# A change to a kernel

A Trainium2 kernel in raw Bass. Each change is traced through the code before it is run; then its result is given, and at the end why.

## The inputs

From the reference program:

~~~python
D_MODEL = 1024
BATCH = 1
SEQ = 512
DEPTH = 2
CHUNK = 64
N_META = 16
N_A_LAYERS = DEPTH // 2
N_B_LAYERS = DEPTH - N_A_LAYERS
CONV_W = 3
HEAD_DIM = 64
N_HEADS = D_MODEL // (2 * HEAD_DIM)
ROT_DIM = HEAD_DIM // 4
ROPE_THETA = 500000.0
Q_BLOCK = 128
N_GROUPS = 4
EXPERTS_PER_GROUP = 8
N_EXPERTS = N_GROUPS * EXPERTS_PER_GROUP
TOP_K = 2
D_EXPERT = 512
ROW_BLOCK = 128
EPS = 1e-6
kernel_name = "yoco_shortconv_diffattn_hiermoe"
_drawn_inputs = setup_inputs
def setup_inputs(seed: int = 0) -> dict:
    key = jax.random.key(seed)
    ks = jax.random.split(key, 24)
    d, f, e = D_MODEL, D_EXPERT, N_EXPERTS
    nrm = lambda k, shp, s: jax.random.normal(k, shp, jnp.float32) * s
    gain = lambda k, shp: 1.0 + 0.02 * jax.random.normal(k, shp, jnp.float32)
    return {
        "x": jax.random.normal(ks[0], (BATCH, SEQ, d), jnp.float32),
        "meta_tokens": nrm(ks[1], (N_META, d), 1.0),
        "a_norm": gain(ks[2], (N_A_LAYERS, d)),
        "a_w_in": nrm(ks[3], (N_A_LAYERS, d, 3 * d), d ** -0.5),
        "a_conv": nrm(ks[4], (N_A_LAYERS, CONV_W, d), CONV_W ** -0.5),
        "a_w_out": nrm(ks[5], (N_A_LAYERS, d, d), d ** -0.5),
        "kv_norm": gain(ks[6], (d,)),
        "w_kv": nrm(ks[7], (d, 2 * d), d ** -0.5),
        "b_norm": gain(ks[8], (N_B_LAYERS, d)),
        "b_w_q": nrm(ks[9], (N_B_LAYERS, d, d), d ** -0.5),
        "b_lambda": nrm(ks[10], (N_B_LAYERS, 4, HEAD_DIM), 0.1),
        "b_subln": gain(ks[11], (N_B_LAYERS, 2 * HEAD_DIM)),
        "b_w_out": nrm(ks[12], (N_B_LAYERS, d, d), d ** -0.5),
        "ffn_norm": gain(ks[13], (DEPTH, d)),
        "r_group": nrm(ks[14], (DEPTH, d, N_GROUPS), d ** -0.5),
        "r_group_b": nrm(ks[15], (DEPTH, N_GROUPS), 0.01),
        "r_expert": nrm(ks[16], (DEPTH, d, e), d ** -0.5),
        "r_expert_b": nrm(ks[17], (DEPTH, e), 0.01),
        "e_gate": nrm(ks[18], (DEPTH, e, d, f), d ** -0.5),
        "e_up": nrm(ks[19], (DEPTH, e, d, f), d ** -0.5),
        "e_down": nrm(ks[20], (DEPTH, e, f, d), f ** -0.5),
        "final_norm": gain(ks[21], (d,)),
    }
def setup_inputs(seed=0):
    import zlib
    import numpy as np
    out = dict(_drawn_inputs(seed))
    spreads = {}
    factors = {'b_norm': 3.684,
     'b_subln': 4.117,
     'r_group_b': 8.0,
     'r_expert_b': 3.019,
     'final_norm': 2.749}
    for name, (base, spread) in spreads.items():
        noise = np.random.default_rng([zlib.crc32(name.encode()), seed]).standard_normal(out[name].shape)
        drawn = base * np.exp(spread * noise) if base else spread * noise
        out[name] = __import__('jax').numpy.asarray(drawn.astype(out[name].dtype))
    for name, factor in factors.items():
        out[name] = (out[name] * factor).astype(out[name].dtype)
    return out
~~~

## The kernel

This version passes the check below. Parts that the changes do not touch are left out, as marked.

~~~python
import math
from contextlib import ExitStack
import concourse.bass as bass
from concourse import mybir
F32 = mybir.dt.float32
F32R = mybir.dt.float32r
U32 = mybir.dt.uint32
I32 = mybir.dt.int32
ALU = mybir.AluOpType
ACT = mybir.ActivationFunctionType
AX = mybir.AxisListType.X
P = 128
D = 1024
KC = D // P
SEQ, META = 512, 16
NX = SEQ // P
LEN = SEQ + META
HALF = LEN // 2
W = 512
FE = 512
FC = FE // P
G, EPG = 4, 8
E = G * EPG
HD, NH = 64, 8
ROT = HD // 4
EPS = 1e-6
LAM_INIT = 0.8 - 0.6 * math.exp(-0.3)
C = 64
NBLK = -(-LEN // C)
SPREAD = 1024
EMPTY = 4 * SPREAD
DH = D // 2
LOW_AT = 32
MAXMORE = 16
MORE_STEPS = 2 * MAXMORE + 4
RING = 6
LEAD = (0, 3, 6, 9)
EARLY = 5
UNIT = KC * W
U_IN, U_AOUT = 0, 6
U_MOE0 = U_AOUT + 4
U_KVQ = U_MOE0 + 3 * (E - len(LEAD))
U_QT = U_KVQ + 12
U_BOUT = U_QT + 1
U_MOE1 = U_BOUT + 4
U_MOE = (U_MOE0, U_MOE1)
ORDER = ("gate", "up", "down")
assert all((U_MOE[l] + 3 * u) % RING < RING - 1 for l in range(2) for u in range(2))
QUARTERS = 4
S_IN, S_AOUT = 0, 3 * KC
S_KVQ = S_AOUT + 2 * QUARTERS
S_BOUT = S_KVQ + 6 * QUARTERS
T_OUT, T_KVQ, T_BOUT = NX + 1, 2 * (NX + 1), 3 * (NX + 1)
PAIRS = E // 2
CONST = {}
# ... lines 56 to 60 left out
NCONST = _at
def rows(t):
    return P if t < NX else META
def cols(t):
    return (META + t * P, META + (t + 1) * P) if t < NX else (0, META)
class Tally:
    def __init__(self, eng, sem):
        self.eng, self.sem, self.n = eng, sem, 0
    def order(self, ins):
        ins.then_inc(self.sem, 1)
        self.n += 1
        self.eng.wait_ge(self.sem, self.n)
def build(nc, x, meta_tokens, a_norm, a_w_in, a_conv, a_w_out, kv_norm, w_kv, b_norm, b_w_q, b_lambda, b_subln,
          b_w_out, ffn_norm, r_group, r_group_b, r_expert, r_expert_b, e_gate, e_up, e_down, final_norm, table, out):
    with ExitStack() as ctx:
        def sb(name, shape, dt=F32):
            return ctx.enter_context(nc.sbuf_tensor(name, shape, dt))
        def sem(name):
            return ctx.enter_context(nc.semaphore(name))
        hn_dram = [nc.dram_tensor(f"hn_rows{l}", [(LEN, SEQ)[l], D], F32).ap() for l in range(2)]
        y_dram = [nc.dram_tensor(f"expert_rows{l}", [2 * SPREAD, D], F32).ap() for l in range(2)]
        hn_halves = [a.rearrange("r (a n) -> (r a) n", a=2) for a in hn_dram]
        y_halves = [a.rearrange("r (a n) -> (r a) n", a=2) for a in y_dram]
        with ExitStack() as names:
            parts = [names.enter_context(nc.sbuf_tensor(f"parts{i}", [P, n], F32R))
# ... lines 86 to 88 left out
        act17 = sb("act17", [P, KC * LEN])
        arena = sb("arena", [P, 2 * KC * LEN + (NX + 1) * D])
        h = sb("h", [P, NX + 1, D])
        nat = sb("nat", [P, 2, D])
# ... lines 93 to 99 left out
        rbias = sb("rbias", [P, 2, G + E])
# ... lines 101 to 103 left out
        rstd = sb("rstd", [P, 8])
# ... lines 105 to 115 left out
        actT = act17[:, :].rearrange("p (k n) -> p k n", k=KC)
# ... lines 117 to 122 left out
        logit = act17[:, 0:180].rearrange("p (t n) -> p t n", t=NX + 1)
# ... lines 124 to 127 left out
        before = act17[:, 1024:1216].rearrange("p (c n) -> p c n", n=E)
# ... lines 129 to 136 left out
        V = arena[:, KC * LEN:KC * LEN + 5 * D].rearrange("p (t n) -> p t n", n=D)
# ... lines 138 to 166 left out
        def y_in(t, k):
            if t == NX and k == 1:
                return square[0:META, :]
            return arena[0:rows(t), (2 * t + k) * D:(2 * t + k + 1) * D]
        def cst(name, r=P):
            a, n = CONST[name]
            return const[0:r, a:a + n]
        ident = cst("ident")
        ps = ctx.enter_context(nc.psum_tensor("ps", [P, 8, W], F32))
        flat = ps[:, :, :].rearrange("p b n -> p (b n)")
# ... lines 177 to 184 left out
        dve_step, act_step = sem("dve_step"), sem("act_step")
        params_ready, conv_turned, conv_ready = sem("params_ready"), sem("conv_turned"), sem("conv_ready")
        w_high_ready, w_low_ready = sem("w_high_ready"), sem("w_low_ready")
        act_high_ready, act_low_ready = sem("act_high_ready"), sem("act_low_ready")
        lam_ready, lam_exp = sem("lam_ready"), sem("lam_exp")
        squared = sem("squared")
        scaled = sem("scaled")
        rstd_ready = sem("rstd_ready")
        turned = [sem(f"turned{n}") for n in range(4)]
        turned_out = [sem(f"turned_out{n}") for n in range(4)]
        in_done, c_copied, u_taken, b_taken = sem("in_done"), sem("c_copied"), sem("u_taken"), sem("b_taken")
        out_done = sem("out_done")
        mixed = sem("mixed")
        logits_done = sem("logits_done")
        hn_stored = [[sem(f"hn_stored{l}{b}") for b in range(2)] for l in range(2)]
        shifted, exped = sem("shifted"), sem("exped")
        members, ranked = sem("members"), sem("ranked")
        placed, more_known = sem("placed"), sem("more_known")
        hidden_ready, hidden_turned = sem("hidden_ready"), sem("hidden_turned")
        tabled, rows_ready = sem("tabled"), sem("rows_ready")
        gathered = [[sem(f"gathered{l}{b}") for b in range(2)] for l in range(2)]
# ... lines 206 to 233 left out
        N_PARAM = 17
        def tiles_of(layer):
            return NX + 1 if layer == 0 else NX
        A_OUT_AT = {KC - 3: (0,), KC - 2: (1,), KC - 1: (2, 3)}
        SPLIT_ORDER = [0, 1]
# ... lines 239 to 241 left out
        SPLITS = {i: n + 1 for n, i in enumerate(SPLIT_ORDER)}
        B_OUT_AT = {n: S_BOUT + i for i, n in enumerate((1, 3, 5, 7, 9, 11, 13, 15))}
        JOBS = ([("k", f, t) for f in range(2) for t in range(NX + 1)]
                + [("v", f, t) for f in range(2) for t in range(NX + 1)]
                + [("q", f, t) for f in range(2) for t in range(NX)])
        LATE = NX - 2
        SPLIT_AFTER = {5 * u + q: S_KVQ + (u + 1) * QUARTERS + q for u in range(5) for q in range(QUARTERS)}
        META_JOBS = [p for p, j in enumerate(JOBS) if j[2] == NX]
        ROT_JOBS = [p for p, j in enumerate(JOBS) if j[0] != "v"]
        STEPS = [(i, hh) for i in range(NX) for hh in range(NH)]
        def keys(i):
            return META + P * (i + 1)
        def o_turned_at(i, a):
            return ps[:, 5 if i < LATE else 2 * (i - LATE) + a, :]
        prob_sum = small[:, 40:64].rearrange("p (b n) -> p b n", n=8)[:, 0:3:2, :]
        def score_view(n):
            i = STEPS[n][0]
            if i < NX - 1:
                return ps[:, 2 * (n % 2):2 * (n % 2) + 2, 0:keys(i)]
            return flat[:, 0:4 * W].rearrange("p (c n) -> p c n", c=2)[:, :, 0:keys(i)]
        MADE = {m + 1 for m in range(U_AOUT, U_MOE0, 2)} | {m + 1 for m in range(U_KVQ, U_QT, 2)} | {m + 1 for m in range(U_BOUT, U_MOE1, 2)} | {U_QT}
        def landing(n):
            return 16 * sum(m not in MADE for m in range(n % RING, n + 1, RING))
        def landed(eng, n):
            eng.wait_ge(ring_landed[n % RING], landing(n))
        def weight_piece(i):
            if i < S_AOUT:
                j, s = divmod(i, 3)
                n = U_IN + 3 * (j // 4) + s
                at = lambda ap: chunks(ap)[:, :, (j % 4) * P:(j % 4 + 1) * P]
                return at(ring[:, n % RING, :]), at(ring_parts[n % RING][:, :]), w_high[:, i % 2], n, None
            base, first = (U_AOUT, S_AOUT) if i < S_KVQ else (U_KVQ, S_KVQ) if i < S_BOUT else (U_BOUT, S_BOUT)
            f, q = divmod(i - first, QUARTERS)
            n = base + 2 * f
            a, b = q * UNIT // QUARTERS, (q + 1) * UNIT // QUARTERS
            return ring[:, n % RING, a:b], ring_parts[n % RING][:, a:b], ring_parts[(n + 1) % RING][:, a:b], n, n + 1
        def row_gain(i, k):
            f, q = divmod(i - S_KVQ, QUARTERS)
            return gain[:, 2 if f < 4 else 4, 2 * q + k:2 * q + k + 1]
        def turned_rows(t):
            return flat[:, t % 2 * KC * P:(t % 2 + 1) * KC * P].rearrange("p (k n) -> p k n", k=KC)
        def act_tile(i):
            group, t = divmod(i, NX + 1)
            a, b = cols(t)
            if group == 3:
                a, b = t * P, (t + 1) * P
            src = (actT, actT2, turned_rows(t), actT)[group]
            src = src[:, :, 0:rows(t)] if group == 2 else src[:, :, a:b]
            high = (front_high, front_high, third_part, front_high)[group][:, :, a:b]
            low = (act17_low, third_part, act17_low, act17_low)[group][:, :, a:b]
            if t == NX and group in (1, 2):
                high, low = packed[:, :, 0:META], packed[:, :, LOW_AT:]
            return src, high, low
        def ring_turn(ex):
            return ex - sum(e < ex for e in LEAD)
        def expert_unit(layer, q, u, part, early):
            n = U_MOE[layer] + 3 * ring_turn(2 * (q if early else EARLY) + u) + ORDER.index(part)
            return n % RING, landing(n) + (0 if early else 16 * (q - EARLY))
        def halved(ap):
            return ap.rearrange("p (a q c) -> p q a c", a=2, c=KC // 2)
        def turned_from(k):
            return k // (KC // 2) * DH + k % (KC // 2)
        def ring_uses(layer, q, u, early):
            if early:
                return U_MOE[layer] + 3 * ring_turn(2 * q + u)
            return q * 6 + (U_MOE[layer] + 3 * (u - len(LEAD)))
        def lead_done(layer, ex):
            return 2 * (len(LEAD) * layer + LEAD.index(ex))
        def lead_landing(layer, ex):
            return 32 * ((len(LEAD) + 1) * layer + 1 + LEAD.index(ex) + (ex > 0))
        def bcast(ap, n, at):
            return ap.unsqueeze(at).to_broadcast([*ap.shape[:at], n, *ap.shape[at:]])
        def load_more(eng, layer):
            eng.wait_ge(more_known, layer + 1)
            return eng.value_load(n_more_i[0:1, 0:1], min_val=0, max_val=MAXMORE)
        @block.sync
        def _(sp):
            free_at = {}
            def unit(n, src, **k):
                if n >= RING:
                    sp.wait_ge(unit_used, free_at[n % RING])
                free_at[n % RING] = n + 1
                sp.dma_start(ring[:, n % RING, :].rearrange("p (k n) -> p k n", **k), src).then_inc(ring_landed[n % RING], 16)
            def split_unit(n, src):
                unit(n, src, k=KC)
                free_at[(n + 1) % RING] = n + 2
# ... lines 328 to 330 left out
            for t in range(1, NX):
                sp.dma_start(h[:, t, :], x[0, t * P:(t + 1) * P, :]).then_inc(x_landed[t], 16)
            sp.dma_start(h[0:META, NX, :], meta_tokens).then_inc(x_landed[NX], 16)
            w_in = a_w_in[0].rearrange("(p k) n -> p k n", k=KC)
            for f in range(2):
# ... lines 336 to 340 left out
            for f in range(2):
                split_unit(U_AOUT + 2 * f, w_o[:, :, f * W:(f + 1) * W])
            def expert_load(layer, part, ex, dst, landing, piece=slice(0, UNIT)):
                w = {"gate": e_gate, "up": e_up, "down": e_down}[part][layer, ex].rearrange("o a b -> (o a) b")
                sp.dma_start(dst[:, piece], w.rearrange("(p k) n -> p (k n)", k=FC if part == "down" else KC)[:, piece]).then_inc(landing, 16)
            def experts(layer):
                done = {"gate": 2, "up": 2, "down": 3}
                def load(ex, u, part, wait):
                    n = U_MOE[layer] + 3 * u + ORDER.index(part)
                    sp.wait_ge(unit_used, free_at[n % RING] if wait is None else wait)
                    expert_load(layer, part, bass.ds(ex, 1), ring[:, n % RING, :], ring_landed[n % RING])
                    free_at[n % RING] = U_MOE[layer] + 3 * (E - len(LEAD) - 2 + u) + done[part]
# ... lines 353 to 368 left out
                def pair(q):
                    for u in range(2):
                        for part in ORDER:
                            load(q * 2 + u, u, part, q * 6 + (U_MOE[layer] + 3 * (u - len(LEAD) - 2) + done[part]))
# ... lines 373 to 427 left out
        def _(pool):
            def alone():
                pool.sem_inc(passed, 1)
# ... lines 431 to 434 left out
            for l in range(2):
                a = l * KC * (G + E)
                pool.dma_start(stage[:, a:a + KC * G], r_group[l].rearrange("(p k) n -> p (k n)", k=KC)).then_inc(param_landed, 16)
                pool.dma_start(stage[:, a + KC * G:a + KC * (G + E)], r_expert[l].rearrange("(p k) n -> p (k n)", k=KC)).then_inc(param_landed, 16)
                pool.dma_start(rbias[:, l, 0:G], r_group_b[l].partition_broadcast(P)).then_inc(param_landed, 16)
                pool.dma_start(rbias[:, l, G:], r_expert_b[l].partition_broadcast(P)).then_inc(param_landed, 16)
            pool.dma_start(stage_conv, a_conv[0].rearrange("w (j p) -> (w j) p", p=P)).then_inc(param_landed, 16)
            pool.dma_start(subln[:, :], b_subln[0].rearrange("(p o) -> p o", o=1)).then_inc(param_landed, 16)
# ... lines 443 to 448 left out
            def root_heads(i):
                pool.wait_ge(heads_meaned, i + 1)
                nc.gpsimd.tensor_tensor(small[:, 32:40], small[:, 24:32], cst("minus_half"), ALU.pow).then_inc(heads_rooted, 1)
                pool.wait_ge(heads_rooted, i + 1)
            def moe(layer):
                nt = tiles_of(layer)
                for t in range(nt):
                    pool.wait_ge(scaled, 5 * (1 + layer) + t + 1)
                    pool.dma_start(hn_dram[layer][t * P:t * P + rows(t), :], nat[0:rows(t), t % 2, :]).then_inc(hn_stored[layer][t % 2], 16)
                for b in range(2):
                    pool.wait_ge(hn_stored[layer][b], 16 * ((nt + 1 - b) // 2))
                pool.wait_ge(rows_ready, 2 * (layer + 1))
                def gather(b, column, n):
                    nc.gpsimd.tensor_copy(src_now[:, b:b + 1], src_row[:, bass.ds(column, 1)]).then_inc(index_set[layer], 1)
                    pool.wait_ge(index_set[layer], n + 1)
                    alone()
                    pool.indirect_dma_start(nat[:, b, 0:DH], None, hn_halves[layer], bass.IndirectOffsetOnAxis(src_now[:, b:b + 1], 0),
                                            bounds_check=2 * (LEN, SEQ)[layer] - 1, oob_is_err=False).then_inc(gathered[layer][b], 16)
# ... lines 467 to 518 left out
        def _(act):
            step = Tally(act, act_step)
            def root_mean_square(phase, t):
                r = rows(t)
                step.order(nc.scalar.activation(nat[0:r, t % 2, :], h[0:r, t, :], ACT.Square, scale=1.0 / math.sqrt(D),
                                                accum_out=ssq[0:r, t:t + 1]))
                nc.scalar.activation(ssq[0:r, t:t + 1], ssq[0:r, t:t + 1], ACT.Sqrt, bias=cst("eps", r)).then_inc(squared, 1)
            def norm_tile(phase, t):
                measure_tile(phase, t)
                scale_tile(phase, t)
            def measure_tile(phase, t):
                if t >= 2:
                    if phase != 2:
                        act.wait_ge(turned[phase], t - 1)
                    if phase in (1, 3):
                        act.wait_ge(hn_stored[(phase - 1) // 2][t % 2], 16 * (t // 2))
                root_mean_square(phase, t)
            def scale_tile(phase, t):
                r = rows(t)
                act.wait_ge(rstd_ready, 5 * phase + t + 1)
                nc.scalar.activation(halved(nat[0:r, t % 2, :]), h[0:r, t, :].rearrange("p (q a c) -> p q a c", a=2, c=KC // 2), ACT.Copy,
                                     scale=rstd[0:r, t:t + 1]).then_inc(scaled, 1)
            def weight_high(i):
                src, _, high, n, n_high = weight_piece(i)
# ... lines 543 to 555 left out
            def act_high(i):
                group, t = divmod(i, NX + 1)
                if group == 0:
                    act.wait_ge(turned_out[0], t + 1)
                elif group == 1:
                    act.wait_ge(b_taken, KC)
# ... lines 562 to 566 left out
                if t == NX and group in (1, 2):
                    src, high = bcast(src, 2, 2), packed[:, :, 0:LOW_AT].rearrange("p k (a n) -> p k a n", a=2)
                nc.scalar.copy(high, src).then_inc(act_high_ready, 1)
            act.wait_ge(const_landed, 32)
            for t in range(NX + 1):
# ... lines 572 to 595 left out
            def moe(layer):
                for t in range(tiles_of(layer)):
                    if t + 1 < tiles_of(layer):
                        act_high((T_OUT, T_BOUT)[layer] + t + 1)
                    act.wait_ge(mixed, (NX + 1) * layer + t + 1)
                    norm_tile(1 + 2 * layer, t)
                for k in range(2):
# ... lines 603 to 646 left out
            for p, (kind, f, t) in enumerate(JOBS):
# ... lines 648 to 658 left out
                if p <= NX:
                    act.wait_ge(rstd_ready, 5 * 2 + t + 1)
                nc.scalar.activation(dst, ps[0:r, 4 + p % 4, :], ACT.Copy, scale=rstd[0:r, t:t + 1]).then_inc(proj_copied, 1)
                if p in SPLIT_AFTER:
                    weight_high(SPLIT_AFTER[p])
            def copy_aT(n):
                i = STEPS[n][0]
                act.wait_ge(a_turned, n + 1)
                if n >= 2:
                    act.wait_ge(av_done, n - 1)
                nc.scalar.copy(probT[n % 2][:, 0:(i + 2) * P], flat[:, 4 * W:4 * W + (i + 2) * P]).then_inc(aT_copied, 1)
            def copy_o(i):
                act.wait_ge(av_done, NH * (i + 1))
                if i >= 2:
                    act.wait_ge(o_turned, 2 * (i - 1))
                nc.scalar.copy(nat[:, i % 2, :], flat[:, 6 * W:8 * W]).then_inc(o_copied, 1)
                act.wait_ge(o_copied, i + 1)
                if i == 0:
                    act.wait_ge(rot_turned, len(ROT_JOBS))
                if i >= 1:
                    act.wait_ge(o_ready, i)
                nc.scalar.activation(square, nat[:, i % 2, :], ACT.Square).then_inc(o_squared, 1)
            for n, (i, hh) in enumerate(STEPS):
                if n >= NH and n % NH == 3:
# ... lines 683 to 699 left out
                act.wait_ge(combined[1], t + 1)
                if t >= 2:
                    act.wait_ge(act_step, step.n)
                root_mean_square(4, t)
        @block.tensor
        def _(pe):
            mm = nc.tensor.matmul
            def turn(phase, t):
                r = rows(t)
                pe.wait_ge(scaled, 5 * (phase - (phase == 3)) + t + 1)
                if t >= 1:
                    pe.wait_ge(turned_out[phase], t)
                for k in range(KC):
                    last = nc.tensor.transpose(flat[:, k * P:k * P + r], nat[0:r, t % 2, turned_from(k):(k // (KC // 2) + 1) * DH:KC // 2], ident[0:r, 0:r])
                last.then_inc(turned[phase], 1)
            pe.wait_ge(const_landed, 32)
            for t in range(NX + 1):
                turn(0, t)
            pe.wait_ge(act_low_ready, NX + 1)
            for j in range(KC):
                for s in range(3):
                    g = 3 * j + s
                    if g == 2:
                        pe.wait_ge(param_landed, 16 * N_PARAM)
                        nc.tensor.transpose(ps[:, 7, 0:3 * KC], stage_conv, ident[0:3 * KC, 0:3 * KC]).then_inc(conv_turned, 1)
                    if g == 3:
                        pe.wait_ge(conv_ready, 1)
# ... lines 727 to 738 left out
                    if j % 4 == 3:
                        pe.wait_ge(in_done, g + 1)
                        pe.sem_inc(unit_used, 1)
            def meta_product(bank, n):
                w_low, w_high = (chunks(ring_parts[m % RING][:, :]) for m in (n, n + 1))
                for k in range(KC):
                    if k:
                        mm(ps[0:META, bank, :], packed[:, k, 0:META], w_low[:, k, :], start=False, stop=False)
                    last = mm(ps[0:LOW_AT + META, bank, :], packed[:, k, :], w_high[:, k, :], start=(k == 0), stop=(k == KC - 1))
                    if not k:
                        mm(ps[0:META, bank, :], packed[:, k, 0:META], w_low[:, k, :], start=False, stop=False)
                return last
            def product(bank, high, low, n, first_piece):
                w_low, w_high = (chunks(ring_parts[m % RING][:, :]) for m in (n, n + 1))
                for k in range(KC):
                    if first_piece is not None and k % 2 == 0:
                        pe.wait_ge(w_low_ready, SPLITS[first_piece + k // 2])
                    for i, (x, w) in enumerate(((high, w_high), (high, w_low), (low, w_high))):
                        last = mm(bank, x[:, k, :], w[:, k, :], start=(k == 0 and i == 0), stop=(k == KC - 1 and i == 2))
                return last
            def out_proj(layer, t):
                r, n = rows(t), (U_AOUT, U_BOUT)[layer]
                tile = (T_OUT, T_BOUT)[layer] + t
                pe.wait_ge(act_low_ready, tile + 1)
                if t >= 2:
                    pe.wait_ge(mixed, (NX + 1) * layer + t - 1)
                b = 4 + 2 * (t % 2)
                _, high, low = act_tile(tile)
                for f in range(2):
                    last = meta_product(b + f, n + 2 * f) if t == NX else product(ps[0:r, b + f, :], high, low, n + 2 * f, (S_AOUT, S_BOUT)[layer] + f * QUARTERS if t == 0 else None)
                last.then_inc(out_done, 1)
            def logits(layer, t):
                r = rows(t)
                pe.wait_ge(turned_out[1 + 2 * layer], t + 1)
                a = cols(t)[0]
                for k in range(KC):
                    last = mm(ps[0:r, 2, t * (G + E):(t + 1) * (G + E)], actT[:, k, a:a + r], wr[:, layer, k, :],
                              start=(k == 0), stop=(k == KC - 1))
                last.then_inc(logits_done, 1)
            def gate_up(b, pair_w, halfway=None):
                for k in range(KC):
                    a, c = divmod(k, KC // 2)
                    x = xT[:, b, (2 * c + a) * C:(2 * c + a + 1) * C]
                    for f in range(2):
                        w = pair_w[:, :, k * FE:(k + 1) * FE].rearrange("p g (m q i) -> p g q m i", q=2, i=2)[:, :, f]
                        last = mm(ps[f * C:(f + 1) * C, 2 + b, :].rearrange("p (g m i) -> p g m i", g=2, i=2), x, w, start=(k == 0), stop=(k == KC - 1))
                    if halfway is not None and k == KC // 2 - 1:
                        last.then_inc(halfway, 1)
                return last
            def turn_block(b):
                pe.sem_inc(passed, 1)
                for c in range(KC // 2):
                    last = nc.tensor.transpose(ps[:, b, c * P:(c + 1) * P], nat[:, b, c:DH:KC // 2], ident)
                return last
            def turn_hidden(b):
                pe.sem_inc(passed, 1)
                for c in range(2):
                    last = nc.tensor.transpose(ps[:, 4 + b, c * P:(c + 1) * P], hidden[:, b, c:FE // 2:2], ident)
                return last
            def down(b, w):
                for f in range(FC):
                    a, c = divmod(f, 2)
                    for o in range(2):
                        last = mm(ps[o * C:(o + 1) * C, 6 + b, :], hT[:, b, (2 * c + a) * C:(2 * c + a + 1) * C],
                                  w[:, f * D + o * DH:f * D + (o + 1) * DH], start=(f == 0), stop=(f == FC - 1))
                return last
            def table_rows(column, nt):
                for n in range(2 * nt):
                    for f in range(2):
                        last = mm(ps[f * C:(f + 1) * C, 2, column:column + E], at_slot[:, n, :], row_of[:, n, :],
                                  start=(n == 0), stop=(n == 2 * nt - 1))
                return last
            def moe(layer):
                nt = tiles_of(layer)
                ph = 1 + 2 * layer
                for t in range(nt):
                    if layer == 1 and t == 0:
                        pe.wait_ge(exp_done, 2 * len(STEPS))
                        for a in range(2):
                            turn_o(LATE, a)
                    out_proj(layer, t)
                    if layer == 1 and t == 0:
                        for a in range(2):
                            turn_o(NX - 1, a)
                        pe.wait_ge(o_copied, NX)
                    if layer == 1 and t == 1:
                        pe.wait_ge(oT_copied, 2 * NX)
                    if t == nt - 1:
                        pe.wait_ge(out_done, (NX + 1) * layer + nt)
                        pe.sem_inc(unit_used, 4)
                    if t == 0:
                        pe.wait_ge(params_ready, 4)
                    if t >= 1:
                        turn(ph, t - 1)
                    if t >= 2:
                        logits(layer, t - 2)
                turn(ph, nt - 1)
                logits(layer, nt - 2)
                logits(layer, nt - 1)
                pe.wait_ge(members, layer + 1)
                span = (nt + 1) * E
                mm(ps[:, 3, 0:span], cst("upper"), member[:, 0:nt + 1, :].rearrange("p t e -> p (t e)"), start=True, stop=False)
                mm(ps[:, 3, 0:span], cst("ones"), before[:, 0:nt + 1, :].rearrange("p t e -> p (t e)"), start=False, stop=True
                   ).then_inc(ranked, 1)
                pe.wait_ge(placed, layer + 1)
                table_rows(0, nt).then_inc(tabled, 1)
                def pair(q, early, last_pair):
# ... lines 846 to 899 left out
            def turn_stream(t):
                r = rows(t)
                pe.wait_ge(combined[0], t + 1)
                if t >= 2:
                    pe.wait_ge(act_low_ready, T_KVQ + t - 1)
                for k in range(KC):
                    last = nc.tensor.transpose(turned_rows(t)[:, k, 0:r], h[0:r, t, k:D:KC], ident[0:r, 0:r])
                last.then_inc(turned[2], 1)
            def project(p):
# ... lines 909 to 915 left out
                if p <= NX:
                    pe.wait_ge(act_low_ready, T_KVQ + t + 1)
                _, high, low = act_tile(T_KVQ + t)
                last = meta_product(4 + p % 4, U_KVQ + 2 * u) if t == NX else product(ps[0:r, 4 + p % 4, :], high, low, U_KVQ + 2 * u, S_KVQ + u * QUARTERS if t == 0 else None)
# ... lines 920 to 923 left out
            def turn_rot(n):
                _, f, t = JOBS[ROT_JOBS[n]]
                r = rows(t)
                pe.wait_ge(roped, n + 1)
                if n >= 2:
                    pe.wait_ge(rot_copied, n - 1)
                for c in range(4):
                    last = nc.tensor.transpose(ps[:, 2 + n % 2, c * P:c * P + r], knat[0:r, n % 2, c * P:(c + 1) * P], ident[0:r, 0:r])
                last.then_inc(rot_turned, 1)
# ... lines 933 to 958 left out
            def turn_a(n):
                i = STEPS[n][0]
                pe.wait_ge(a_ready, n + 1)
                if n >= 1:
                    pe.wait_ge(aT_copied, n)
                for j in range(i + 1):
                    nc.tensor.transpose(flat[:, 4 * W + j * P:4 * W + (j + 1) * P], prob[:, n % 3, 0, META + j * P:META + (j + 1) * P], ident)
                nc.tensor.transpose(flat[:, 4 * W + (i + 1) * P:4 * W + (i + 2) * P], prob[:, n % 3, 0, 0:P], ident).then_inc(a_turned, 1)
            def weigh(n):
                i, hh = STEPS[n]
                pe.wait_ge(aT_copied, n + 1)
                if hh == 0 and i >= 1:
                    pe.wait_ge(o_copied, i)
                o = flat[:, 6 * W + hh * P:6 * W + (hh + 1) * P]
                mm(o, probT[n % 2][:, (i + 1) * P:(i + 2) * P], V[:, NX, hh * P:(hh + 1) * P], start=True, stop=False)
                for j in range(i + 1):
                    last = mm(o, probT[n % 2][:, j * P:(j + 1) * P], V[:, j, hh * P:(hh + 1) * P], start=False, stop=(j == i))
                last.then_inc(av_done, 1)
            def turn_o(i, a):
                pe.wait_ge(o_ready, i + 1)
                for k in range(KC // 2):
                    c = a * KC // 2 + k
                    last = nc.tensor.transpose(o_turned_at(i, a)[:, k * P:(k + 1) * P], nat[:, i % 2, c * P:(c + 1) * P], ident)
                last.then_inc(o_turned, 1)
# ... lines 983 to 1007 left out
        def _(dve):
            v = nc.vector
            step = Tally(dve, dve_step)
            order = step.order
            def rstd_tile(phase, t):
                r = rows(t)
                dve.wait_ge(squared, 5 * phase + t + 1)
                v.reciprocal(rstd[0:r, t:t + 1], ssq[0:r, t:t + 1]).then_inc(rstd_ready, 1)
            def gained(dst, t, g):
                r = rows(t)
                return v.tensor_tensor(dst, flat[:, 0:KC * P].rearrange("p (k n) -> p k n", k=KC)[:, :, 0:r],
                                       bcast(gain[:, g, :], r, 2), ALU.mult)
            def weight_low(i):
                src, low, high, _, _ = weight_piece(i)
                dve.wait_ge(w_high_ready, SPLITS[i])
                if S_KVQ <= i < S_BOUT:
                    for k in range(2):
                        part = slice(k * W, (k + 1) * W)
                        last = v.scalar_tensor_tensor(low[:, part], src[:, part], row_gain(i, k), high[:, part], ALU.mult, ALU.subtract)
                else:
                    last = v.tensor_tensor(low, src, high, ALU.subtract)
                last.then_inc(w_low_ready, 1)
            def act_low(i):
                src, high, low = act_tile(i)
                dve.wait_ge(act_high_ready, i + 1)
                return v.tensor_tensor(low, src, high, ALU.subtract).then_inc(act_low_ready, 1)
            dve.wait_ge(const_landed, 32)
            rstd_tile(0, 0)
            for t in range(NX + 1):
                if t < NX:
                    rstd_tile(0, t + 1)
                dve.wait_ge(turned[0], t + 1)
                gained(actT[:, :, cols(t)[0]:cols(t)[1]], t, 0).then_inc(turned_out[0], 1)
                if t >= 1:
                    act_low(t - 1)
# ... lines 1043 to 1081 left out
            def first_max(vals, n, width, top, index, onehot):
                tmp = work[:, 0:n, 0:width]
                iota = bcast(cst("iota")[:, 0:width], n, 1)
                order(v.tensor_reduce(top, vals, AX, ALU.max))
                order(v.tensor_tensor(tmp, vals, bcast(top, width, 2), ALU.is_equal))
                order(v.scalar_tensor_tensor(tmp, tmp, -100.0, bcast(cst("iota100")[:, 0:width], n, 1), ALU.mult, ALU.add))
                order(v.tensor_reduce(index, tmp, AX, ALU.min))
                order(v.tensor_tensor(onehot, iota, bcast(index, width, 2), ALU.is_equal))
            def moe(layer):
                nt = tiles_of(layer)
                ph = 1 + 2 * layer
                def add_tile(t):
                    r, b = rows(t), 4 + 2 * (t % 2)
                    dve.wait_ge(out_done, (NX + 1) * layer + t + 1)
                    if t == NX:
                        order(v.tensor_tensor(h[0:r, t, :], h[0:r, t, :], flat[LOW_AT:LOW_AT + r, b * W:(b + 2) * W], ALU.add))
                    v.tensor_tensor(h[0:r, t, :], h[0:r, t, :], flat[0:r, b * W:(b + 2) * W], ALU.add).then_inc(mixed, 1)
                def take_tile(t):
                    dve.wait_ge(turned[ph], t + 1)
                    gained(actT[:, :, cols(t)[0]:cols(t)[1]], t, ph).then_inc(turned_out[ph], 1)
                for t in range(nt):
                    if t + 1 < nt:
                        act_low((T_OUT, T_BOUT)[layer] + t + 1)
                    add_tile(t)
                    if t >= 1:
                        take_tile(t - 1)
                    rstd_tile(ph, t)
                take_tile(nt - 1)
                dve.wait_ge(logits_done, (NX + 1) * layer + nt)
                lg = ps[:, 2, 0:nt * (G + E)].rearrange("p (t n) -> p t n", t=nt)
                if nt > NX:
                    order(v.memset(logit[:, NX, :], 0.0))
                    v.tensor_tensor(logit[0:META, NX, :], lg[0:META, NX, :], rbias[0:META, layer, :], ALU.add).then_inc(dve_step, 1)
                    step.n += 1
                order(v.tensor_tensor(logit[:, 0:NX, :], lg[:, 0:NX, :], bcast(rbias[:, layer, :], NX, 1), ALU.add))
                L = logit[:, 0:nt, :]
                gtop, gidx, psum_g, e1 = rv[:, 0, 0:nt], rv[:, 1, 0:nt], rv[:, 2, 0:nt], rv[:, 3, 0:nt]
                v0, v1, i0, i1, pg = (rv[:, c, 0:nt] for c in range(4, 9))
                ghot = hot[:, 0, 0:nt, 0:G]
                first_max(L[:, :, 0:G], nt, G, gtop, gidx, ghot)
                ex = cand[:, 0:nt, 0:G]
                v.tensor_tensor(ex, L[:, :, 0:G], bcast(gtop, G, 2), ALU.subtract).then_inc(shifted, 1)
                prod = work[:, 0:nt, :]
                order(v.tensor_tensor(prod.rearrange("p t (g e) -> p t g e", g=G), L[:, :, G:].rearrange("p t (g e) -> p t g e", g=G),
# ... lines 1126 to 1155 left out
                order(v.tensor_reduce(ranks, work[:, 0:2 * nt, :], AX, ALU.add))
                v.tensor_tensor(at_slot[:, 0:2 * nt, :], bcast(cst("slot"), 2 * nt, 1), bcast(ranks, C, 2), ALU.is_equal).then_inc(placed, 1)
                order(v.tensor_copy(counted[:, :], ps[0:1, 3, nt * E:(nt + 1) * E]))
                flags = spread.rearrange("p (b e) -> p b e", e=E)
# ... lines 1160 to 1171 left out
                def row_numbers(table, t3, dst, src, note):
                    add, row, fold = (t3[:, c, :] for c in range(3))
                    note(v.tensor_scalar(add, table, 0.0, float(EMPTY), ALU.is_equal, ALU.mult))
                    note(v.scalar_tensor_tensor(row, table, -1.0, add, ALU.add, ALU.add))
                    note(v.tensor_scalar(fold, row, float(SPREAD), -2.0 * SPREAD, ALU.is_ge, ALU.mult))
                    note(v.tensor_scalar(row, row, 2.0, cst("half"), ALU.mult, ALU.add))
                    return v.tensor_copy(dst, row), v.tensor_tensor(src, row, fold, ALU.add)
# ... lines 1179 to 1181 left out
                def take_x(b):
                    shape = dict(c=KC // 2, a=2)
                    g = block_gain[:, layer, :].rearrange("p (a c) -> p c a", a=2)
                    return v.tensor_tensor(xT[:, b, :].rearrange("p (c a n) -> p c a n", **shape),
                                           ps[:, b, :].rearrange("p (c a n) -> p c a n", **shape), bcast(g, C, 3), ALU.mult)
                def pair(q, last):
                    for u in range(2):
                        dve.wait_ge(silu_ready, E * layer + q * 2 + u + 1)
                        v.tensor_tensor(hidden[:, u, :], silu[:, u, :], ps[:, 2 + u, FE // 2:], ALU.mult).then_inc(hidden_ready, 1)
                        if not (last and u == 1):
                            dve.wait_ge(x_turned, E * layer + q * 2 + u + 2)
                            take_x(1 - u).then_inc(xT_ready, 1)
# ... lines 1194 to 1206 left out
                    def mo(ins):
                        nonlocal n0
                        ins.then_inc(more_order, 1)
                        n0 += 1
                        dve.wait_ge(more_order, n0)
# ... lines 1212 to 1234 left out
            def combine(layer, t):
                r = rows(t)
                dve.wait_ge(y_landed[layer][t], 32)
                order(v.scalar_tensor_tensor(h[0:r, t, :], y_in(t, 0), gate[0:r, 0, t:t + 1], h[0:r, t, :], ALU.mult, ALU.add))
                v.scalar_tensor_tensor(h[0:r, t, :], y_in(t, 1), gate[0:r, 1, t:t + 1], h[0:r, t, :], ALU.mult, ALU.add
                                       ).then_inc(combined[layer], 1)
# ... lines 1241 to 1249 left out
            def rotate(n):
# ... lines 1251 to 1256 left out
                X = knat[0:r, n % 2, :].rearrange("p (g d) -> p g d", d=HD)[:, :, 0:ROT]
                A = rope[0:r, 0:8 * ROT].rearrange("p (g d) -> p g d", g=8)
                B = rope[0:r, 8 * ROT:16 * ROT].rearrange("p (g d) -> p g d", g=8)
# ... lines 1260 to 1266 left out
            def take_rot(n):
                kind, f, t = JOBS[ROT_JOBS[n]]
                r = rows(t)
                dve.wait_ge(rot_turned, n + 1)
                dst, a = (kT, cols(t)[0]) if kind == "k" else (qT, t * P)
                src = ps[:, 2 + n % 2, :].rearrange("p (c n) -> p c n", c=4)[:, :, 0:r]
                v.tensor_copy(dst[:, 4 * f:4 * f + 4, a:a + r], src).then_inc(rot_copied, 1)
            def add_meta(p):
                kind, f, _ = JOBS[p]
                dst = V[0:META, NX, f * W:(f + 1) * W] if kind == "v" else knat[0:META, ROT_JOBS.index(p) % 2, :]
                dve.wait_ge(proj_copied, p + 1)
                v.scalar_tensor_tensor(dst, ps[LOW_AT:LOW_AT + META, 4 + p % 4, :], rstd[0:META, NX:NX + 1], dst,
                                       ALU.mult, ALU.add).then_inc(meta_added, 1)
                dve.wait_ge(meta_added, META_JOBS.index(p) + 1)
# ... lines 1281 to 1294 left out
            def maxima(n):
                i = STEPS[n][0]
                s = score_view(n)
                for c0, c1 in ((0, 2),) if i < NX - 1 else ((0, 1), (1, 2)):
                    dve.wait_ge(scores_done, 2 * n + c1)
                    order(v.memset(s[0:HD, c0:c1, keys(i) - HD:keys(i)], -3.4028235e38))
                    o = 4 + 2 * (n % 2)
                    v.tensor_reduce(small[:, o + c0:o + c1], s[:, c0:c1, :], AX, ALU.max, negate=True).then_inc(max_ready, c1 - c0)
            def difference(n):
                k = keys(STEPS[n][0])
                i, hh = STEPS[n]
                ratio, second = small[:, 12:13], small[:, 48 + n % 3:49 + n % 3]
                dve.wait_ge(exp_done, 2 * n + 2)
                if n:
                    dve.wait_ge(a_ready, n)
                order(v.reciprocal(small[:, 13:14], second))
                order(v.tensor_scalar(ratio, prob_sum[:, i % 2, hh:hh + 1], small[:, 13:14], lam[:, 5:6], ALU.mult, ALU.mult))
                v.scalar_tensor_tensor(prob[:, n % 3, 0, 0:k], prob[:, n % 3, 1, 0:k], ratio, prob[:, n % 3, 0, 0:k],
                                       ALU.mult, ALU.add).then_inc(a_ready, 1)
            def mean_heads(i):
                dve.wait_ge(o_squared, i + 1)
                order(v.tensor_reduce(small[:, 16:24], square.rearrange("p (h d) -> p h d", d=P), AX, ALU.add))
                sums = prob_sum[:, i % 2, :]
                order(v.scalar_tensor_tensor(small[:, 24:32], sums, EPS, sums, ALU.mult, ALU.mult))
                v.scalar_tensor_tensor(small[:, 24:32], small[:, 16:24], 1.0 / P, small[:, 24:32], ALU.mult, ALU.add).then_inc(heads_meaned, 1)
            def norm_heads(i):
                dve.wait_ge(heads_rooted, i + 1)
                o = nat[:, i % 2, :].rearrange("p (h d) -> p h d", d=P)
                v.tensor_tensor(o, o, bcast(small[:, 32:40], P, 2), ALU.mult).then_inc(o_ready, 1)
            def take_o(i, a):
                dve.wait_ge(o_turned, 2 * i + a + 1)
                v.tensor_scalar(actT[:, a * KC // 2:(a + 1) * KC // 2, i * P:(i + 1) * P], o_turned_at(i, a).rearrange("p (k n) -> p k n", k=KC // 2), subln[:, :], None,
                                ALU.mult).then_inc(oT_copied, 1)
# ... lines 1328 to 1358 left out
_INS = ["x", "meta_tokens", "a_norm", "a_w_in", "a_conv", "a_w_out", "kv_norm", "w_kv", "b_norm", "b_w_q", "b_lambda", "b_subln",
# ... lines 1360 to 1363 left out
    def put(name, values):
        a, n = CONST[name]
        t[:, a:a + n] = values
# ... lines 1367 to 1391 left out
def kernel(**inputs):
# ... lines 1393 to 1397 left out
    for name in _INS:
        a = _np.ascontiguousarray(inputs[name])
        arrays[f"in_{name}"] = a
        args.append(nc.dram_tensor(f"in_{name}", a.shape, mybir.dt.from_np(a.dtype), kind="ExternalInput").ap())
    table = constants()
    arrays["in_table"] = table
    args.append(nc.dram_tensor("in_table", table.shape, F32, kind="ExternalInput").ap())
    args.append(nc.dram_tensor("out", (1, SEQ, D), F32, kind="ExternalOutput").ap())
# ... lines 1406 to 1409 left out
~~~

## The check

Each version is built for the chip and then run in the instruction-level simulator with its race detector on. The run must end, and the outputs must be finite and agree with the reference within bounds. A version can fail by a data race, a semaphore race, a deadlock, NaN or inf, wrong values, a read of memory that it has not written, or a refusal by the build. The simulator fills memory that was never written with NaN and refuses most reads of bytes that still belong to an earlier tile.

## Change 1, to the kernel above

~~~diff
--- before.py
+++ after.py
@@ -193,7 +193,7 @@
         turned = [sem(f"turned{n}") for n in range(4)]
         turned_out = [sem(f"turned_out{n}") for n in range(4)]
         in_done, c_copied, u_taken, b_taken = sem("in_done"), sem("c_copied"), sem("u_taken"), sem("b_taken")
-        out_done = sem("out_done")
+        out_done, out_half = sem("out_done"), sem("out_half")
         mixed = sem("mixed")
         logits_done = sem("logits_done")
         hn_stored = [[sem(f"hn_stored{l}{b}") for b in range(2)] for l in range(2)]
@@ -528,7 +528,7 @@
                 scale_tile(phase, t)
             def measure_tile(phase, t):
                 if t >= 2:
-                    if phase != 2:
+                    if phase == 0:
                         act.wait_ge(turned[phase], t - 1)
                     if phase in (1, 3):
                         act.wait_ge(hn_stored[(phase - 1) // 2][t % 2], 16 * (t // 2))
@@ -706,11 +706,15 @@
             mm = nc.tensor.matmul
             def turn(phase, t):
                 r = rows(t)
-                pe.wait_ge(scaled, 5 * (phase - (phase == 3)) + t + 1)
+                if phase == 0:
+                    pe.wait_ge(scaled, t + 1)
+                else:
+                    pe.wait_ge(mixed, (NX + 1) * (phase // 2) + t + 1)
                 if t >= 1:
                     pe.wait_ge(turned_out[phase], t)
                 for k in range(KC):
-                    last = nc.tensor.transpose(flat[:, k * P:k * P + r], nat[0:r, t % 2, turned_from(k):(k // (KC // 2) + 1) * DH:KC // 2], ident[0:r, 0:r])
+                    rows_in = nat[0:r, t % 2, turned_from(k):(k // (KC // 2) + 1) * DH:KC // 2] if phase == 0 else h[0:r, t, k:D:KC]
+                    last = nc.tensor.transpose(flat[:, k * P:k * P + r], rows_in, ident[0:r, 0:r])
                 last.then_inc(turned[phase], 1)
             pe.wait_ge(const_landed, 32)
             for t in range(NX + 1):
@@ -756,17 +760,20 @@
                     for i, (x, w) in enumerate(((high, w_high), (high, w_low), (low, w_high))):
                         last = mm(bank, x[:, k, :], w[:, k, :], start=(k == 0 and i == 0), stop=(k == KC - 1 and i == 2))
                 return last
-            def out_proj(layer, t):
+            def out_proj(layer, t, f):
                 r, n = rows(t), (U_AOUT, U_BOUT)[layer]
                 tile = (T_OUT, T_BOUT)[layer] + t
-                pe.wait_ge(act_low_ready, tile + 1)
-                if t >= 2:
-                    pe.wait_ge(mixed, (NX + 1) * layer + t - 1)
+                if f == 0:
+                    pe.wait_ge(act_low_ready, tile + 1)
+                    if t >= 2:
+                        pe.wait_ge(mixed, (NX + 1) * layer + t - 1)
                 b = 4 + 2 * (t % 2)
                 _, high, low = act_tile(tile)
-                for f in range(2):
-                    last = meta_product(b + f, n + 2 * f) if t == NX else product(ps[0:r, b + f, :], high, low, n + 2 * f, (S_AOUT, S_BOUT)[layer] + f * QUARTERS if t == 0 else None)
-                last.then_inc(out_done, 1)
+                last = meta_product(b + f, n + 2 * f) if t == NX else product(ps[0:r, b + f, :], high, low, n + 2 * f, (S_AOUT, S_BOUT)[layer] + f * QUARTERS if t == 0 else None)
+                if f == 1:
+                    last.then_inc(out_done, 1)
+                elif t == NX:
+                    last.then_inc(out_half, 1)
             def logits(layer, t):
                 r = rows(t)
                 pe.wait_ge(turned_out[1 + 2 * layer], t + 1)
@@ -816,7 +823,10 @@
                         pe.wait_ge(exp_done, 2 * len(STEPS))
                         for a in range(2):
                             turn_o(LATE, a)
-                    out_proj(layer, t)
+                    out_proj(layer, t, 0)
+                    if t >= 1:
+                        turn(ph, t - 1)
+                    out_proj(layer, t, 1)
                     if layer == 1 and t == 0:
                         for a in range(2):
                             turn_o(NX - 1, a)
@@ -829,11 +839,8 @@
                     if t == 0:
                         pe.wait_ge(params_ready, 4)
                     if t >= 1:
-                        turn(ph, t - 1)
-                    if t >= 2:
-                        logits(layer, t - 2)
+                        logits(layer, t - 1)
                 turn(ph, nt - 1)
-                logits(layer, nt - 2)
                 logits(layer, nt - 1)
                 pe.wait_ge(members, layer + 1)
                 span = (nt + 1) * E
@@ -1092,28 +1099,41 @@
                 ph = 1 + 2 * layer
                 def add_tile(t):
                     r, b = rows(t), 4 + 2 * (t % 2)
-                    dve.wait_ge(out_done, (NX + 1) * layer + t + 1)
                     if t == NX:
-                        order(v.tensor_tensor(h[0:r, t, :], h[0:r, t, :], flat[LOW_AT:LOW_AT + r, b * W:(b + 2) * W], ALU.add))
-                    v.tensor_tensor(h[0:r, t, :], h[0:r, t, :], flat[0:r, b * W:(b + 2) * W], ALU.add).then_inc(mixed, 1)
+                        for f in range(2):
+                            dve.wait_ge((out_half, out_done)[f], (1, NX + 1)[f])
+                            for a in (LOW_AT, 0):
+                                part = slice(f * W, (f + 1) * W)
+                                add = v.tensor_tensor(h[0:r, t, part], h[0:r, t, part], ps[a:a + r, b + f, :], ALU.add)
+                                if (f, a) != (1, 0):
+                                    order(add)
+                        add.then_inc(mixed, 1)
+                    else:
+                        dve.wait_ge(out_done, (NX + 1) * layer + t + 1)
+                        v.tensor_tensor(h[0:r, t, :], h[0:r, t, :], flat[0:r, b * W:(b + 2) * W], ALU.add).then_inc(mixed, 1)
                 def take_tile(t):
                     dve.wait_ge(turned[ph], t + 1)
                     gained(actT[:, :, cols(t)[0]:cols(t)[1]], t, ph).then_inc(turned_out[ph], 1)
                 for t in range(nt):
+                    if t >= 1:
+                        rstd_tile(ph, t - 1)
                     if t + 1 < nt:
                         act_low((T_OUT, T_BOUT)[layer] + t + 1)
-                    add_tile(t)
                     if t >= 1:
                         take_tile(t - 1)
-                    rstd_tile(ph, t)
+                    add_tile(t)
                 take_tile(nt - 1)
+                rstd_tile(ph, nt - 1)
                 dve.wait_ge(logits_done, (NX + 1) * layer + nt)
                 lg = ps[:, 2, 0:nt * (G + E)].rearrange("p (t n) -> p t n", t=nt)
+                dve.wait_ge(rstd_ready, 5 * ph + nt)
                 if nt > NX:
                     order(v.memset(logit[:, NX, :], 0.0))
-                    v.tensor_tensor(logit[0:META, NX, :], lg[0:META, NX, :], rbias[0:META, layer, :], ALU.add).then_inc(dve_step, 1)
+                    v.scalar_tensor_tensor(logit[0:META, NX, :], lg[0:META, NX, :], rstd[0:META, NX:NX + 1], rbias[0:META, layer, :],
+                                           ALU.mult, ALU.add).then_inc(dve_step, 1)
                     step.n += 1
-                order(v.tensor_tensor(logit[:, 0:NX, :], lg[:, 0:NX, :], bcast(rbias[:, layer, :], NX, 1), ALU.add))
+                order(v.tensor_tensor(logit[:, 0:NX, :], lg[:, 0:NX, :], bcast(rstd[:, 0:NX], G + E, 2), ALU.mult))
+                order(v.tensor_tensor(logit[:, 0:NX, :], logit[:, 0:NX, :], bcast(rbias[:, layer, :], NX, 1), ALU.add))
                 L = logit[:, 0:nt, :]
                 gtop, gidx, psum_g, e1 = rv[:, 0, 0:nt], rv[:, 1, 0:nt], rv[:, 2, 0:nt], rv[:, 3, 0:nt]
                 v0, v1, i0, i1, pg = (rv[:, c, 0:nt] for c in range(4, 9))
~~~

### Trace

1. Hunks in order.
 - New semaphore `out_half`.
 - `measure_tile`: ACT waits `turned` only in phase 0.
 - `turn`: phases 1 and 3 wait `mixed` instead of `scaled` and transpose `h` instead of `nat`, into banks 0-1.
 - `out_proj` takes `f`; one half per call, bank 4+2*(t%2)+f; `out_half` is raised after half 0 of the meta tile.
 - PE `moe`: `turn(ph, t - 1)` goes between the halves; logits run one tile earlier (bank 2).
 - DVE: meta add by halves; `rstd_tile` later; `take_tile(t-1)` before `add_tile(t)`; `rstd` multiplies the logits.

2. Does transposing `h` keep the channel order? `halved` puts h column q*8+a*4+c at nat column a*512+q*4+c. The old slice for k=4a+c starts at a*512+c with step 4, so it picked h columns q*8+k. `h[0:r, t, k:D:KC]` picks the same. The order is kept.

3. Scaling: the turned tile now lacks rstd, so the logits are linear in raw h times gain, and rstd per row is applied afterwards. Rows of `lg` are tokens and `rstd[:, 0:NX]` is [128,4] broadcast to [128,4,36]; shapes agree. The meta tile uses `rstd[0:META, NX:NX + 1]` as a pointer scalar. Each instruction has at most one PSUM input, which VectorE allows. The wait `rstd_ready >= 5*ph+nt` gives 10 in layer 0 and 19 in layer 1; phases contribute 5, 5, 5, 4, so both are exact. The algebra holds.

4. `nat` after the removed waits: in phases 1 and 3 PE no longer reads it through `turn`. ACT still waits `hn_stored` for t>=2. In layer 1, `turn_o(2,a)` reads nat[0] before `out_proj(1,0,·)`, and `turn_o(3,a)` reads nat[1] before `out_proj(1,1,·)`; ACT rewrites these after `mixed` 6 and 7, which follow those products. Ordered.

5. Banks 0-1 in layer 1: `turn(3,0)` now runs before `pe.wait_ge(oT_copied, 2 * NX)`, and `turn_o(LATE, a)` had used banks 0-1. Is `take_o(2,·)` finished? `turn(3,0)` waits `mixed >= 6`, raised by DVE in `add_tile(0)`. The printed DVE tile loop has no `take_o`, while its `act_low` calls need those columns, so `take_o` stands ahead of the loop on the same FIFO engine. The calls themselves are in left-out lines, but this dependence places them. Logits still follow the `oT_copied` wait. No conflict shown here.

6. Meta add, layer 0, t=4: half 0 fills bank 4 and raises `out_half` to 1; PE turns tile 3 in banks 0-1, then fills bank 5 and raises `out_done` to 5. DVE waits 1 and then 5. Adds (0,32), (0,0), (1,32) go through `order`; the last raises `mixed`. Different banks, and each pair on the same bytes is ordered.

7. Cycle check, t=2: PE half 0 needs `act_low` of tile 2, done in DVE trip 1; `turn(1)` needs `mixed` of tile 1, the end of DVE trip 1; DVE trip 2 needs ACT's square of tile 1, which needs the same `mixed`, then ACT copies tile 3 high, DVE does `act_low(3)`, then `take_tile(1)` after `turn(1)`. PE half 1 follows, then `add_tile(2)`. After the loop `turn(nt-1)` waits for the last `mixed`, `take_tile(nt-1)` follows, then `rstd_tile(nt-1)`. No cycle on the printed lines; logits are counted nt times.

8. `take_tile` before `add_tile`: which bytes does `gained(actT[:, :, cols(t)[0]:cols(t)[1]], ...)` overwrite, and is PE still reading any? In `act_tile`, group 3 (layer 1's output projection) has src `actT`, low `act17_low`, columns t*P to (t+1)*P. Groups 0 and 3 subtract from `actT` into `act17_low` at the same columns. `parts{i}` are F32R tensors entered under a separate ExitStack `names`, ahead of `act17` and `arena`; the names match, `act17_low` being the F32R name for the bytes of `act17`, with the low part made in place. The defining lines are left out, yet group 1 supports this: with src `actT2` its low goes to `third_part`, leaving `act17` free for `take_tile`.

9. Numbers for layer 1, t=1. Low of tile 1 is `act17` columns 128..255 of each k. `take_tile(0)` writes `cols(0)` = 16..143. They share columns 128..143, for all eight k. PE reads low in `product`, `(low, w_high)`, in both halves.
 - Before: DVE ran `add_tile(1)`, with `dve.wait_ge(out_done, ...)` for tile 1, and then `take_tile(0)`; both halves had ended.
 - After: `take_tile(0)` waits only `turned[3] >= 1`, raised by `turn(3, 0)`, which PE issues after half 0 and before half 1.

10. Does another wait close it? Before the write DVE has `rstd_tile(3,0)` (ACT's `squared`), `act_low(T_BOUT+2)` (ACT's `act_high_ready`) and `turned`. None follows half 1. On PE, half 1 has no wait on `turned_out`: `if f == 0:` guards its waits and a `w_low_ready` wait exists only for t=0. So DVE's write of columns 128..143 and half 1's reads of them are unordered. The Trainium skill's architecture page says engines run in parallel and synchronise only through semaphores. The same meets t=2 (256..271) and t=3 (384..399).

11. Layer 0 is spared: its low lies in `third_part`, or `packed` for meta. Is `high` hit in layer 1? It lies in `front_high`, separate from `actT`. Only the low part is struck.

12. Weighing: values could also go wrong, since 16 token rows of half 1 may use new activations as the low part; but the unordered pair exists on every schedule and a race detector would meet it first. No deadlock or build refusal was found. The one inference is the alias of `act17_low` onto `act17`, well supported by the in-place pattern. The forecast is a data race in layer 1 between `take_tile(t-1)` and `out_proj(1, t, 1)`.

Verdict before the run: it fails with a data race (chance of passing: 6 in 100).

### Result

The version failed with a data race.

~~~text
RaceCondition: Single-core race (core 0)
WRITE(act17) without proper synchronization with prior op READ(parts6) which is PE instruction #3650, but this WRITE is only synchronized with PE instructions through #3647.
Prior Instruction I-5803 :  PE Matmult out=[dt.float32@ps_set+3584:[[4096, 128], [1, 512]]] in=[dt.float32r@parts2_set:[[4096, 128], [1, 512]], dt.float32r@parts6_set+128:[[4224, 128], [1, 128]]] start_tensor_calc=False stop_tensor_calc=False tile_size=(128, 128) tile_position=(0, 0) 
Current Instruction I-8149 : DVE TensorTensor wait:S[turned3]>=1 out=[dt.float32@act17_set+16:[[4224, 128], [528, 8], [1, 128]]] in=[dt.float32@ps_set:[[4096, 128], [1, 1024]], dt.float32@gain_set+24:[[40, 128], [1, 8], [0, 128]]] op=AluOpType.mult  update:S[turned_out3]++1
Prior Instruction Traceback:
  File 
~~~

## Trying a fix

Steps 8 to 10 found this: I-8149 writes act17+16 after turned3>=1, while PE #3650 reads parts6+128 for bank 7 (ps+3584), half 1 of tile 1. Layer 1 must wait for `out_done` before `take_tile(t - 1)`; `add_tile(t)` already supplies that wait.

~~~diff
--- before.py
+++ after.py
@@ -1120,7 +1120,9 @@
                     if t + 1 < nt:
                         act_low((T_OUT, T_BOUT)[layer] + t + 1)
-                    if t >= 1:
+                    if t >= 1 and layer == 0:
                         take_tile(t - 1)
                     add_tile(t)
+                    if t >= 1 and layer == 1:
+                        take_tile(t - 1)
                 take_tile(nt - 1)
                 rstd_tile(ph, nt - 1)
~~~

In layer 1 each take now follows the wait for both halves, so the reads at columns 128, 256 and 384 have ended. PE half 1 needs no `turned_out`, and the next `turn` needs only the previous take, so no cycle appears. Counts stay equal. What remains is a fault in the later layer 1 steps or in the routing values, which the stopped run never reached; both look unlikely. Chance of passing: 88 in 100.

The patched version passed the check.

The pass confirms that the layer 1 race is gone and that no second fault stops the check; the patched version was not run on a chip. The patch cures the fault and gives up the overlap of `take_tile(t - 1)` with half 1 in layer 1. "must wait" is too strong: in layer 1, writing and reading turned tile t at columns t*P to (t+1)*P would also keep this write off the low part that half 1 reads. "needs only the previous take" is false: `turn` also waits for `mixed`.

## Why change 1 failed

The deciding rule, from the Trainium skill's architecture page, "The Big Picture", is that engines run in parallel and unsynchronised access to the same memory is a real hazard. Before the change, `add_tile(t)` with its `out_done` wait stood ahead of `take_tile(t - 1)` on DVE, and that order covered both halves. The values on a chip could be wrong too: half 1 could take new activations as the low part of 16 token columns (not run).

The trace in hindsight. The forecast was right, by the real cause, and steps 9 and 10 decided it. Recounted, the overlaps are 128..143, 256..271 and 384..399 for t=1, 2, 3. Step 8 had to infer the `act17_low` alias, because its defining lines are left out; the message settles it by pairing `WRITE(act17)` with `READ(parts6)`. Step 5 placed `take_o` from unseen calls; the patched version raised no race there in the simulator.

To carry over. When a write is moved ahead of a wait for another engine, or that engine's work is split around the signal the write waits on, compare the bytes written with those that the work after the signal still reads or writes, including aliased names and offsets such as the 16 meta columns. Where they meet, order the two with another wait, or keep the bytes apart.
